# A change to a kernel

A Trainium2 kernel in raw Bass. Each change is traced through the code before it is run; then its result is given, and at the end why.

## The inputs

From the reference program:

~~~python
D_MODEL = 1024
BATCH = 1
SEQ = 256
DEPTH = 1
ATT_HEAD_DIM = 128
ATT_HEADS = 8
ATT_WIDTH = ATT_HEADS * ATT_HEAD_DIM
MOBA_BLOCK = 256
MOBA_TOPK = 3
MOBA_QCHUNK = 64
REL_BUCKETS = 32
REL_MAX_DIST = 2048
MLSTM_HEADS = 4
MLSTM_WIDTH = D_MODEL
MLSTM_HEAD_DIM = MLSTM_WIDTH // MLSTM_HEADS
MLSTM_CHUNK = 64
QKV_BLOCK = 4
CONV_WIDTH = 4
MIX_WIDTH = ATT_WIDTH + MLSTM_WIDTH
IN_COLS = 4 * ATT_WIDTH + 2 * MLSTM_WIDTH
RMS_EPS = 1e-6
LN_EPS = 1e-5
_first_inputs = first_inputs
_narrow_inputs = first_inputs
CHUNK = 64
Q_BLOCK = 128
HEAD_DIM = 64
N_DIFF_HEADS = 4
N_SB_HEADS = 8
DIFF_WIDTH = N_DIFF_HEADS * 2 * HEAD_DIM
SB_WIDTH = N_SB_HEADS * HEAD_DIM
MIX_WIDTH_2 = DIFF_WIDTH + SB_WIDTH
IN_WIDTH = 3 * MIX_WIDTH_2
D_FF = 4 * D_MODEL
ROPE_THETA = 10000.0
NORM_EPS = 1e-6
N_MOD = 6
DEPTH_3 = 2
MEM_LEN = 256
MEM_HEADS = 4
MEM_WIDTH = MEM_HEADS * HEAD_DIM
MIX_WIDTH_3 = D_MODEL
CONV_CH = MIX_WIDTH_3 - MEM_WIDTH
CONV_WIDTH_3 = 31
SWA_Q_HEADS = 12
WINDOW = 128
def setup_inputs(seed=0):
    out = dict(first_inputs(seed))
    for name, value in second_inputs(seed + 1).items():
        if name != "x":
            out[name + "_2"] = value
    for name, value in third_inputs(seed + 2).items():
        if name != "x":
            out[name + "_3"] = value
    return out
def setup_inputs(seed=0):
    import zlib
    import numpy as np
    out = dict(_drawn_inputs(seed))
    spreads = {}
    factors = {'mix_norm_g_2': 6.391,
     'lambda_q1_2': 3.499,
     'lambda_k1_2': 3.386,
     'lambda_k2_2': 3.326,
     'diff_subln_g_2': 3.196,
     'ffn_norm_g_2': 3.861,
     'mem_norm_g_3': 2.861,
     'mem_k_norm_g_3': 4.863,
     'cv_memq_norm_g_3': 5.591,
     'sw_k_norm_g_3': 2.979,
     'sw_memq_norm_g_3': 6.935}
    for name, (base, spread) in spreads.items():
        noise = np.random.default_rng([zlib.crc32(name.encode()), seed]).standard_normal(out[name].shape)
        drawn = base * np.exp(spread * noise) if base else spread * noise
        out[name] = jnp.asarray(drawn.astype(out[name].dtype))
    for name, factor in factors.items():
        out[name] = (out[name] * factor).astype(out[name].dtype)
    return out
~~~

## The kernel

This version passes the check below. Parts that the changes do not touch are left out, as marked.

~~~python
from contextlib import ExitStack
import numpy as np
import concourse.bass as bass
from concourse import mybir
F32 = mybir.dt.float32
F32R = mybir.dt.float32r
I32 = mybir.dt.int32
ALU = mybir.AluOpType
ACT = mybir.ActivationFunctionType
AX = mybir.AxisListType.X
P = 128
S = 256
NT = S // P
D = 1024
# ... lines 15 to 28 left out
NEXP, FFE = 8, 3584
EXTRA = (2 * S) // (P + 1)
NROUND = NEXP + EXTRA
RING = 7
PIECE = 2048
# ... lines 34 to 37 left out
GROUPS = FFE // 512
ROUND_PIECES = [p for g in range(GROUPS + 1) for p in
                [(w, g, h) for w in ("xgate", "xup") for h in range(2) if g < GROUPS] + [("xdown", 2 * g + h - 2) for h in range(2) if g]]
HALVES = 2 * len(ROUND_PIECES)
def ffn_order(ups, down, n):
# ... lines 43 to 49 stand in the diff
SPLIT_SLOTS = 3
OUT2 = (2, 3, 0, 1)
B1_ORDER = [4096, 4608, 5120, 5632, 0, 512, 1024, 1536, 2048, 2560, 3072, 3584]
B1_BETWEEN = {1: 3072, 3: 3584}
# ... lines 54 to 60 left out
def constants():
# ... lines 62 to 95 left out
    parts = {
        "ident": np.eye(P), "ones": np.ones((P, P)),
        "upto": np.concatenate([p <= t, p + P <= t], 1), "before": np.concatenate([p < t, p + P < t], 1),
# ... lines 99 to 106 left out
    at, out, n = {}, [], 0
    parts = {k: parts[k] for k in EARLY + tuple(k for k in parts if k not in EARLY)}
    for k, a in parts.items():
        at[k] = (n, n + a.shape[1])
# ... lines 111 to 115 left out
        self.name, self.sem, self.val, self.base = name, sem, val, base
class Count:
    def __init__(self, known=None):
        self.known, self.seen, self.n, self.sems = known, {}, {}, {}
        self.loop, self.start, self.per = None, {}, {}
# ... lines 121 to 124 left out
    def enter(self, r):
        self.loop, self.start = r, dict(self.n)
    def leave(self):
# ... lines 128 to 132 left out
        self.loop = None
    def value(self, name, v):
        per = self.known.per.get(name, 0) if self.known else 0
        return v if self.loop is None or per == 0 else self.loop * per + v
    def sig(self, name, *key, by=1):
        self.n[name] = self.n.get(name, 0) + by
        self.seen[(name,) + key] = self.n[name]
        return Signal(name, self.sem(name), self.value(name, self.n[name]), self.n[name])
    def at(self, name, *key):
        v = self.known.seen[(name,) + key] if self.known else 1
        return self.sem(name), self.value(name, v)
    def before(self, name, *key):
        v = self.known.seen[(name,) + key] - self.known.per[name] if self.known else 1
        return self.sem(name), self.value(name, v)
# ... lines 147 to 179 left out
class Stream:
# ... lines 181 to 188 left out
    def half_wait(self, hp, ahead=0):
        name, v = self.known.halves[(hp - MSLOTS) % HALVES] if self.known else ("piece_used", 1)
# ... lines 191 to 202 left out
    def place(self, key):
        return self.known.landing[key][0] if self.known else 0
    def landed(self, key, ahead=0):
        s, v = self.known.landing[key] if self.known else (0, 16)
        per = 16 * len(ROUND_PIECES) // RING
        return self.c.sem(f"landed{s}"), self.c.loop * per + (ahead * per + v)
    def ready(self, key):
        s, v = self.known.landing[key] if self.known else (0, 16)
        return self.c.sem(f"landed{s}"), v
def program(nc, A, out, const_at, known=None, upto=9):
    c = Count(known[0] if known else None)
    J = Jobs(c, known[1] if known else None)
    W = Stream(c, known[2] if known else None)
    ctx = ExitStack()
    with ctx:
# ... lines 218 to 221 left out
        def sb(name, *shape, dt=F32):
            return ctx.enter_context(nc.sbuf_tensor(name, [P, *shape], dt))
        n_early, n_consts = max(const_at[k][1] for k in EARLY), max(b for _, b in const_at.values())
        consts = sb("consts", n_consts)
        def C(name, n=0):
            a, b = const_at[name]
            v = consts[:, a:b]
            return v.rearrange("p (a b) -> p a b", a=n) if n else v
        ident, ones = C("ident"), C("ones")
        ring = sb("ring", RING, PIECE)
# ... lines 232 to 260 left out
        with ExitStack() as phase:
            def sa(name, *shape):
                return phase.enter_context(nc.sbuf_tensor(name, [P, *shape], F32))
# ... lines 264 to 269 left out
        with ExitStack() as phase:
            def sp_(name, *shape, dt=F32R):
                return phase.enter_context(nc.sbuf_tensor(name, [P, *shape], dt))
# ... lines 273 to 279 left out
        with ExitStack() as phase:
            def se(name, *shape, dt=F32):
                return phase.enter_context(nc.sbuf_tensor(name, [P, *shape], dt))
            w_hi, w_lo = se("w_hi", SPLITS, PIECE // 2, dt=F32R), se("w_lo", SPLITS, PIECE // 2, dt=F32R)
            with ExitStack() as inner:
                def sf(name, *shape, dt=F32R):
                    return inner.enter_context(nc.sbuf_tensor(name, [P, *shape], dt))
# ... lines 287 to 289 left out
        with ExitStack() as phase:
            def sm(name, *shape, dt=F32R):
                return phase.enter_context(nc.sbuf_tensor(name, [P, *shape], dt))
            x_hi, x_lo = sm("x_hi", MSLOTS, PIECE // 2), sm("x_lo", MSLOTS, PIECE // 2)
            act_hi, act_lo = sm("act_hi", 8, P), sm("act_lo", 8, P)
            hg_hi, hg_lo = sm("hg_hi", KC, P), sm("hg_lo", KC, P)
            ey_hi, ey_lo = sm("ey_hi", D), sm("ey_lo", D)
            esg, eact = sm("esg", 2, 512, dt=F32), sm("eact", 2, 512, dt=F32)
            Pm, gsel, pmT = sm("Pm", NT, P, dt=F32), sm("gsel", 4, dt=F32), sm("pmT", S)
            gcol = sm("gcol", 4, dt=F32)
        ps = [ctx.enter_context(nc.psum_tensor(f"bank{i}", [P, 512], F32)) for i in range(4)]
        acc = [ctx.enter_context(nc.psum_tensor(f"sum{i}", [P, 512], F32)) for i in range(4)]
# ... lines 302 to 356 left out
        for g, group in enumerate(vgroups):
            r, loads = 0, []
            for name, n in group:
# ... lines 360 to 364 left out
                else:
                    first = 96 if g == 3 else 0
# ... lines 367 to 379 left out
        def _(sp):
# ... lines 381 to 386 left out
            def piece(key, *loads):
# ... lines 388 to 391 left out
                if base[0] is not None:
                    i = n - base[0] - RING
                    hp = (2 * i + 1) % HALVES
                    sp.wait_ge(*(c.at if i >= 0 and hp >= AHEAD else c.before)("lo_ready", hp))
# ... lines 396 to 401 left out
                for dst, src in loads:
                    sp.dma_start(dst(ring[:, s, :]), src).then_inc(c.sem(f"landed{s}"), 16)
# ... lines 404 to 471 left out
            if upto >= 5:
# ... lines 473 to 488 left out
                n_rounds = sp.value_load(ridi[0:1, 15:16], min_val=NEXP, max_val=NROUND)
# ... lines 490 to 505 left out
        def _(pe):
            mm = nc.tensor.matmul
            def landed(key):
                s, v = W.known.landing[key] if W.known else (0, 16)
                pe.wait_ge(c.sem(f"landed{s}"), v if c.loop is None else c.loop * 96 + v)
# ... lines 511 to 1084 left out
            def rms_spread(g, banks):
                pe.wait_ge(*c.at("rms_rows", g))
                for y in range(banks):
                    b = J.fill(pe, "swb", g, y)
                    for j in range(2):
                        last = mm(ps[b][:, j * S:(j + 1) * S], C("rows8", 4)[0:8, 2 * y + j, :], rms8[0:8, g, :], start=True, stop=True)
# ... lines 1091 to 1190 left out
            for t in range(NT):
                for k in range(t + 1):
                    mm(ps[b][:, t * 8:t * 8 + 8], C("before", 2)[:, k, t * P:(t + 1) * P], rt[:, 1, k, :], start=(k == 0), stop=(k == t))
# ... lines 1194 to 1212 left out
            def scatter(t, h, bank):
                for x in (ey_hi, ey_lo):
                    last = mm(bank[:, :], pmT[:, t * P:(t + 1) * P], x[:, h * 512:(h + 1) * 512], start=(x is ey_hi), stop=(x is ey_lo))
                return last
            gather("first")
            pe.wait_ge(*c.at("rounds_ready"))
            n_rounds = pe.value_load(ridi[0:1, 15:16], min_val=NEXP, max_val=NROUND)
            with pe.Fori(0, n_rounds) as r:
                c.enter(r)
                def split(hp):
                    pe.wait_ge(*(c.before if hp < AHEAD else c.at)("lo_ready", hp))
                    return x_hi[:, hp % MSLOTS, :], x_lo[:, hp % MSLOTS, :]
# ... lines 1225 to 1230 left out
                def widen(key, weight, g):
                    b = J.fill(pe, key, g)
                    for q in range(4):
                        hp = 2 * ROUND_PIECES.index((weight, g, q // 2)) + q % 2
                        hi, lo = split(hp)
                        if key == "xg" and g == 0 and q % 2 == 0:
                            pe.wait_ge(*c.before("gathered", "next", q // 2))
                        for j in range(2):
                            k = 2 * q + j
                            cols = slice(j * 512, (j + 1) * 512)
# ... lines 1241 to 1249 left out
                def narrow(g):
                    pe.wait_ge(*J.emptied("xt", g))
                    for k in range(4 * g, 4 * g + 4):
                        hp = 2 * ROUND_PIECES.index(("xdown", k // 2)) + k % 2
                        hi, lo = split(hp)
                        for a, w in ((act_hi, hi), (act_hi, lo), (act_lo, hi)):
                            for h in range(2):
                                last = mm(acc[h][:, :], a[:, k % 8, :], w[:, h * 512:(h + 1) * 512],
                                          start=(k == 0 and a is act_hi and w is hi), stop=(k == FFE // P - 1 and a is act_lo))
                        s = c.sig("piece_used", "xdown", k)
                        last.then_inc(s.sem, 1)
                        W.half_free(hp, s)
                def narrow_last(g):
# ... lines 1263 to 1265 left out
                    for k in ks:
                        w[k] = split(2 * ROUND_PIECES.index(("xdown", k // 2)) + k % 2)
                        for x in w[k]:
                            mm(acc[0][:, :], act_hi[:, k % 8, :], x[:, 0:512], start=False, stop=False)
                    pe.wait_ge(*J.emptied("xt", g))
                    for k in ks:
                        last = mm(acc[0][:, :], act_lo[:, k % 8, :], w[k][0][:, 0:512], start=False, stop=(k == ks[-1]))
                    last.then_inc(c.sig("half_summed").sem, 1)
                    for k in ks:
                        hp = 2 * ROUND_PIECES.index(("xdown", k // 2)) + k % 2
                        mm(acc[1][:, :], act_hi[:, k % 8, :], w[k][0][:, 512:D], start=False, stop=False)
                        mm(acc[1][:, :], act_hi[:, k % 8, :], w[k][1][:, 512:D], start=False, stop=False)
                        last = mm(acc[1][:, :], act_lo[:, k % 8, :], w[k][0][:, 512:D], start=False, stop=(k == ks[-1]))
                        s = c.sig("piece_used", "xdown", k)
                        last.then_inc(s.sem, 1)
                        W.half_free(hp, s)
# ... lines 1282 to 1289 stand in the diff
                        turn_act(g - 1)
                    widen("xu", "xup", g)
                    if g == 0:
                        pe.wait_ge(*c.at("x_added", 0))
                        scatter(1, 0, acc[2])
                        scatter(1, 1, acc[3]).then_inc(c.sig("scattered", 1).sem, 1)
# ... lines 1296 to 1298 left out
                gather("next")
                narrow(GROUPS - 2)
                turn_act(GROUPS - 1)
                narrow_last(GROUPS - 1)
# ... lines 1303 to 1309 stand in the diff
        @block.scalar
        def _(act):
            def do(ins, s=None):
                s = s or c.sig("act_step")
                ins.then_inc(s.sem, 1)
                act.wait_ge(s.sem, s.val)
            def go(ins, s):
                ins.then_inc(s.sem, 1)
# ... lines 1318 to 1324 left out
            for t in range(NT):
                do(f(st[:, 2 + t:3 + t], st[:, t:t + 1], ACT.Sqrt, scale=1.0 / D, bias=st[:, 63:64]), c.sig("root", "pre", t))
            def copy(dst, key, cols=512, lo=0, rows=slice(0, P), func=ACT.Copy):
# ... lines 1328 to 1331 left out
            def exps(stage, i, segs, buf, sink=None):
                act.wait_ge(*c.at("max_ready", stage, i))
                for t, col, nk in segs:
                    x = tile(stage)[:, buf, col:col + nk * P]
                    do(f(x, x, ACT.Exp, bias=smx[:, buf, t:t + 1], accum_out=smx[:, buf, 2 + t:3 + t]),
                       c.sig("exp_done", stage, i) if t == 1 and sink is None else None)
                if sink is not None:
# ... lines 1339 to 1345 left out
            def head_rms(stage, raws, q0=0):
                for q, raw in enumerate(raws, q0):
# ... lines 1348 to 1353 left out
                    do(f(rsw[:, q % 2, :], ps[J.bank(stage, q)][:, :], ACT.Sqrt, scale=1.0 / H64, bias=C("eps")[:, 0:1]),
# ... lines 1355 to 1358 left out
            for q in (1, 3):
                act.wait_ge(*J.full("pre", q))
                for j in range(2):
                    k = 2 * q + j
                    do(f(hT[:, k, :], ps[J.bank("pre", q)][:, j * S:(j + 1) * S], ACT.Copy, scale=vec("g_pre", k)),
# ... lines 1364 to 1381 left out
            copy(aT[0:8, 0:S], ("gates",), S, rows=slice(0, 8))
# ... lines 1383 to 1389 left out
            do(f(lg[:, :, 4:8], lg[:, :, 0:4], ACT.Exp, scale=-1.0))
# ... lines 1391 to 1393 left out
            for i in range(MH):
# ... lines 1395 to 1398 left out
                do(f(mcol[:, i, 6:8], mcol[:, i, 4:6], ACT.Exp, scale=-1.0), c.sig("exp_done", "m", i))
# ... lines 1400 to 1403 left out
            for first, lo, n in ((255, 0, P), (127, P, S)):
                act.dma_start(relbias[:, :, lo:lo + n],
                              bass.AP(tensor=relrow.tensor, offset=first, ap=[[HEADS1 * 511 - 1, P], [511, HEADS1], [1, n]]))\
# ... lines 1407 to 1420 left out
            def roots(stage, *ts):
                s0 = 4 * NORMS.index(stage)
                for t in ts:
                    ss, r = st[:, s0 + t:s0 + t + 1], st[:, s0 + 2 + t:s0 + 3 + t]
                    for h in range(2):
                        act.wait_ge(*c.at("x_part", stage, 2 * t + h))
                        do(f(junk[:, 512:1024], xres[:, t, h * 512:(h + 1) * 512], ACT.Square, accum_out=ss))
                        if h == 0:
                            do(f(r, ss, ACT.Identity, scale=1.0 / D, bias=C("eps")[:, 0:1]))
                        else:
                            do(f(r, ss, ACT.Sqrt, scale=1.0 / D, bias=r), c.sig("root", stage, t))
            def gains(stage, gain):
                for q in (1, 3):
                    act.wait_ge(*J.full(stage, q))
                    for j in range(2):
                        k = 2 * q + j
                        do(f(hT[:, k, :], ps[J.bank(stage, q)][:, j * S:(j + 1) * S], ACT.Copy, scale=gain(k)), J.free(stage, q) if j else None)
            def high_gains(stage, gain, shift=None, hi=hT_hi):
                def take(q):
                    act.wait_ge(*J.full(stage, q))
                    for j in range(2):
                        k, x = 2 * q + j, hparts[q][:, j * S:(j + 1) * S]
                        b = ps[J.bank(stage, q)][:, j * S:(j + 1) * S]
                        do(f(x, b, ACT.Identity, scale=gain(k), bias=shift(k)) if shift else f(x, b, ACT.Copy, scale=gain(k)),
                           J.free(stage, q) if j else None)
                def high_part(q):
                    act.wait_ge(*J.emptied(stage, q))
                    do(f(pair(hi, q), hparts[q], ACT.Copy), c.sig("h_high", stage, q))
# ... lines 1449 to 1455 left out
            def split_high(upto):
                for hp in range(split_at[0], upto):
                    key = SPLIT_KEYS[hp // 2]
                    if hp % 2 == 0:
                        act.wait_ge(*W.ready(key))
                    if hp >= SPLIT_SLOTS:
                        act.wait_ge(*W.split_used(hp - SPLIT_SLOTS))
                    lo = (hp % 2) * (PIECE // 2)
                    go(f(d_hi[:, hp % SPLIT_SLOTS, :], ring[:, W.place(key), lo:lo + PIECE // 2], ACT.Copy), c.sig("d_hi", hp))
# ... lines 1465 to 1467 left out
            for x in range(2 * NT):
                act.wait_ge(*(c.at("piece_used", "b1", 3) if x == 3 else c.at("sums", "b1", x)))
                ss, r = st[:, 4 + x:5 + x], st[:, 40 + x // 2:41 + x // 2]
                do(f(logit[:, x, :], acc[x][:, :], ACT.Square, accum_out=ss))
                if x % 2:
                    do(f(r, ss, ACT.Sqrt, scale=1.0 / D, bias=r), c.sig("root", "post1", x // 2))
                else:
                    do(f(r, ss, ACT.Identity, scale=1.0 / D, bias=C("eps")[:, 0:1]))
# ... lines 1476 to 1479 left out
            def take_wide(g, *dsts):
                for q, dst in enumerate(dsts):
                    act.wait_ge(*c.at("wide_done", g, q))
                    do(f(dst, acc[2 * (g % 2) + q][:, :], ACT.Copy), c.sig("wide_free", g, q))
            def both(x):
                return x.rearrange("p a b -> p (a b)")
            def softplus(i):
# ... lines 1487 to 1490 left out
                do(f(x, x, ACT.Exp, scale=-1.0))
# ... lines 1492 to 1550 left out
            def high_parts(stage):
                at_ = [0]
                def high(upto):
                    for hp in range(at_[0], min(upto, 2 * len(FFN[stage]))):
                        key = W.ffn_key(stage, hp // 2)
                        if hp % 2 == 0:
                            act.wait_ge(*W.ready(key))
                        if hp >= SPLITS:
                            act.wait_ge(*W.ffn_used(stage, hp - SPLITS))
                        lo = (hp % 2) * (PIECE // 2)
                        go(f(w_hi[:, hp % SPLITS, :], ring[:, W.place(key), lo:lo + PIECE // 2], ACT.Copy), c.sig("ff_hi", stage, hp))
                        at_[0] = hp + 1
                return high
            def ffn(stage, high, name_in, func):
                for p, (name, g) in enumerate(FFN[stage]):
                    high(2 * p + SPLITS + 1)
# ... lines 1567 to 1570 left out
            high = high_parts("ff")
            high(SPLITS)
# ... lines 1573 to 1575 left out
            ffn("ff", high, "ff1", ACT.Relu)
# ... lines 1577 to 1584 left out
            def cm_exps(h):
                act.wait_ge(*c.at("cm_max", h))
                for t in range(NT):
                    do(f(logit[:, h, t * S:(t + 1) * S], ps[J.bank("cmS", h)][:, t * S:(t + 1) * S], ACT.Exp, scale=H64 ** -0.5,
                         bias=smx[:, h, t:t + 1], accum_out=smx[:, h, 2 + t:3 + t]), J.free("cmS", h) if t else None)
            def memory(stage):
                for i in range(MEMH + 3):
# ... lines 1592 to 1595 left out
                    if i >= 3:
                        m, h = 64 * ((i - 3) % 2), i - 3
                        copy(mix3[m:m + 64, 6 + h // 2, :], (stage + "O", h), S, rows=slice(m, m + 64))
            def taps(first, end):
                for n in range(first, end):
# ... lines 1601 to 1604 left out
                    go(f(diag[:, n % DIAGS, :], ident, ACT.Copy, scale=col), c.sig("tap_ready", n))
# ... lines 1606 to 1632 left out
            do(f(lnw[:, 1, :], ps[J.bank("cvar")][:, 0:S], ACT.Sqrt, scale=1.0 / CONV, bias=C("eps")[:, 1:2]), J.free("cvar"))
            do(f(sg3[:, 3, 0:1], ones[:, 0:1], ACT.Silu))
            flat = lambda v: v.rearrange("p a b -> p (a b)")
            for k in range(CC):
                act.wait_ge(*c.at("conv_normed", k))
                do(f(mix3[:, k, :], cT[:, k, :], ACT.Silu, scale=vec("cv_ln_g_3", k), bias=vec("cv_ln_b_3", k)),
                   c.sig("conv_act", k))
            high = high_parts("dn")
            high(SPLITS)
            do(f(st[:, 62:63], st[:, 63:64], ACT.Sqrt))
            roots("cvf", 0, 1)
            for q in range(KC // 2):
                act.wait_ge(*J.full("cvf", q))
                for j in range(2):
                    k = 2 * q + j
                    do(f(hT_hi[:, k, :], ps[J.bank("cvf", q)][:, j * S:(j + 1) * S], ACT.Copy, scale=vec("cv_ffn_norm_g_3", k)),
                       c.sig("h_high", "cvf", q) if j else None)
            ffn("dn", high, "gate", ACT.Silu)
            if upto < 4:
                return
            def sw_take(key, n, *parts):
# ... lines 1654 to 1658 left out
                for i, (dst, lo, cols, gain) in enumerate(parts):
                    do(f(dst, x[:, lo:lo + cols], ACT.Copy, scale=vec(gain)), J.free(*key) if i == len(parts) - 1 else None)
            def sw_root(g):
                act.wait_ge(*J.full("swr", g))
                do(f(rms8[0:8, g, :], ps[J.bank("swr", g)][0:8, 0:S], ACT.Sqrt, scale=1.0 / H64, bias=C("eps")[0:8, 0:1]), J.free("swr", g))
# ... lines 1664 to 1675 left out
            for i in range(SW_PAIRS + SM_PAIRS + 2):
                if i < SW_PAIRS + SM_PAIRS:
                    m = smp[:, i % 3, :]
                    for j in range(2):
                        h = 2 * i + j
                        act.wait_ge(*c.at("pair_max", h))
                        for t, col, nk in T384 if i < SW_PAIRS else T512:
                            x = slog[:, h % 6, col:col + nk * P]
                            if i < SW_PAIRS:
                                do(f(x, x, ACT.Exp, scale=-1.0, bias=m[:, 2 * j + t:2 * j + t + 1],
                                     accum_out=m[:, 4 + 2 * j + t:5 + 2 * j + t]))
                            else:
                                do(f(x, ps[J.bank("aS", h)][:, col:col + nk * P], ACT.Exp, scale=H64 ** -0.5, bias=m[:, 2 * j + t:2 * j + t + 1],
# ... lines 1689 to 1692 left out
                    else:
                        do(f(m[:, 12:13], m[:, 12:13], ACT.Copy), c.sig("pair_exp", i))
                if i >= 2:
                    if i >= 4:
                        act.wait_ge(*J.full("aO", i - 4))
                    for h in (2 * i - 4, 2 * i - 3):
                        n = 384 if i - 2 < SW_PAIRS else 512
                        copy(logit[:, h % 4, 0:n], ("aT", h), n)
            if upto < 5:
                return
            for hp in range(AHEAD):
                if hp % 2 == 0:
                    act.wait_ge(*W.ready(ROUND_PIECES[hp // 2]))
                s, lo = W.place(ROUND_PIECES[hp // 2]), (hp % 2) * (PIECE // 2)
                go(f(x_hi[:, hp, :], ring[:, s, lo:lo + PIECE // 2], ACT.Copy), c.sig("hi_ready", "first", hp))
            do(f(aT[:, 510:511], ones[:, 0:1], ACT.Sqrt))
            roots("moe", 0, 1)
            gains("moe", lambda k: vec("sw_ffn_norm_g_3", k))
            copy(aT[0:NEXP, 0:S], ("router",), S, rows=slice(0, NEXP))
            do(f(aT[:, 510:511], ones[:, 0:1], ACT.Exp))
            act.wait_ge(*c.at("router_max"))
            for t in range(NT):
                do(f(rt[:, 2, t, :], rt[:, 0, t, :], ACT.Exp, bias=xtr[:, t, 0:1]), c.sig("exp_done", "router") if t else None)
            for q in range(2):
                act.wait_ge(*J.full("hgfirst", q))
                do(f(flat(hg_hi[:, 4 * q:4 * q + 4, :]), ps[J.bank("hgfirst", q)][:, :], ACT.Copy), c.sig("gather_high", "first", q))
            act.wait_ge(*c.at("rounds_ready"))
            n_rounds = act.value_load(ridi[0:1, 15:16], min_val=NEXP, max_val=NROUND)
            with act.Fori(0, n_rounds) as r:
                c.enter(r)
                at_, next_ = [AHEAD], [0]
                def high(upto):
                    for hp in range(at_[0], upto):
                        if hp % 2 == 0:
                            act.wait_ge(*W.landed(ROUND_PIECES[hp // 2]))
                        act.wait_ge(*W.half_wait(hp))
                        s, lo = W.place(ROUND_PIECES[hp // 2]), (hp % 2) * (PIECE // 2)
                        go(f(x_hi[:, hp % MSLOTS, :], ring[:, s, lo:lo + PIECE // 2], ACT.Copy), c.sig("hi_ready", hp))
                    at_[0] = upto
                def high_next(upto):
                    for hp in range(next_[0], upto):
                        if hp % 2 == 0:
                            act.wait_ge(*W.landed(ROUND_PIECES[hp // 2], ahead=1))
                        act.wait_ge(*W.half_wait(hp, ahead=1))
                        s, lo = W.place(ROUND_PIECES[hp // 2]), (hp % 2) * (PIECE // 2)
                        go(f(x_hi[:, hp % MSLOTS, :], ring[:, s, lo:lo + PIECE // 2], ACT.Copy), c.sig("hi_ready", hp))
                    next_[0] = upto
                def act_high(g):
# ... lines 1741 to 1750 stand in the diff
                    if g >= 2:
                        act.wait_ge(*J.emptied("xu", g - 2))
                    copy(esg[:, g % 2, :], ("xg", g), func=ACT.Silu)
                    if g:
                        act_high(g - 1)
                    if g == 1:
                        act.wait_ge(*J.full("pmT"))
                        do(f(pmT[:, :], ps[J.bank("pmT")][:, 0:S], ACT.Copy))
                        do(f(gcol[:, 0:1], ps[J.bank("pmT")][:, S:S + 1], ACT.Copy), J.free("pmT"))
                high(HALVES - 1)
                for q in range(2):
# ... lines 1762 to 1776 stand in the diff
            def do(ins, s=None):
                s = s or c.sig("vec_step")
                ins.then_inc(s.sem, 1)
                dve.wait_ge(s.sem, s.val)
# ... lines 1781 to 1791 left out
            def norm(stage, src, dst=nrm, before=lambda t: None):
                s0 = 4 * NORMS.index(stage)
                for t in range(NT):
                    before(t)
# ... lines 1796 to 1808 left out
            def logits(stage, i, segs, buf, scale, bias, slope=None, sink=None):
# ... lines 1810 to 1812 left out
                if bias is None:
                    do(v.tensor_scalar(x, b[:, 0:n], scale, None, ALU.mult), J.free(stage + "S", i))
                else:
                    do(v.scalar_tensor_tensor(x, b[:, 0:n], scale, bias, ALU.mult, ALU.add), J.free(stage + "S", i))
                if slope is not None:
                    do(v.scalar_tensor_tensor(x, C("dist"), slope, x, ALU.mult, ALU.add))
                for t, col, nk in segs:
                    do(v.tensor_reduce(smx[:, buf, t:t + 1], tile(stage)[:, buf, col:col + nk * P], AX, ALU.max, negate=True),
                       c.sig("max_ready", stage, i) if t and sink is None else None)
                if sink is not None:
# ... lines 1823 to 1837 left out
            def add_sums(stage, into, last, gate=None):
                def add(t, h):
                    dve.wait_ge(*(c.at(*last) if t + h == 2 else c.at("sums", stage, 2 * t + h)))
                    x, a = xres[:, t, h * 512:(h + 1) * 512], acc[2 * t + h][:, :]
                    if gate is not None:
# ... lines 1843 to 1851 left out
            def scale_x(stage, t, h):
                r = st[:, 4 * NORMS.index(stage) + 2 + t:4 * NORMS.index(stage) + 3 + t]
                cs = slice(h * 512, (h + 1) * 512)
                do(v.tensor_scalar(nrm[:, t, cs], xres[:, t, cs], r, None, ALU.mult), c.sig("normed", stage, 2 * t + h))
# ... lines 1856 to 1859 left out
            def norm_x(stage, make, between=None, late=False):
# ... lines 1861 to 1870 left out
                if between is not None:
# ... lines 1872 to 1875 left out
            def split_gains(stage, gain, shift=None, hi=hT_hi, lo=hT_lo):
# ... lines 1877 to 1882 left out
                for q in range(KC // 2):
                    dve.wait_ge(*c.at("h_high", stage, q))
                    do(v.tensor_tensor(pair(lo, q), hparts[q], pair(hi, q).bitcast(F32), ALU.subtract), c.sig("h_split", stage, q))
            def split(hi, lo, x, s):
                do(v.tensor_copy(hi, x))
                do(v.tensor_tensor(lo, x, hi.bitcast(F32), ALU.subtract), s)
            def low_parts(stage):
                at_ = [0]
                def low(upto):
                    for hp in range(at_[0], min(upto, 2 * len(FFN[stage]))):
                        key = W.ffn_key(stage, hp // 2)
                        dve.wait_ge(*c.at("ff_hi", stage, hp))
                        lo, s = (hp % 2) * (PIECE // 2), c.sig("ff_lo", stage, hp)
                        v.tensor_tensor(w_lo[:, hp % SPLITS, :], ring[:, W.place(key), lo:lo + PIECE // 2],
                                        w_hi[:, hp % SPLITS, :].bitcast(F32), ALU.subtract).then_inc(s.sem, 1)
                        if hp % 2:
                            W.free(key, s)
                        at_[0] = hp + 1
                return low
# ... lines 1902 to 1907 left out
            s = c.sig("lo_ready", "credit", by=HALVES)
# ... lines 1909 to 1916 left out
            def ada_sum(*places):
                for x in places:
                    if x >= 4:
                        dve.wait_ge(*J.full("ada", ADA[x - 4]))
                    for h in range(2):
                        key, y = ("ada", 512 * ADA[x], h), adasum[x % 4]
                        dve.wait_ge(*W.ready(key))
                        w = ring[:, W.place(key), :].rearrange("p (k n) -> p k n", k=4)
# ... lines 1925 to 1960 left out
            for m in range(24):
                w = wraw[:, m, :]
                do(v.tensor_tensor(bd[:, m, :].rearrange("p (n o) -> p n o", o=4), rep(w, 32),
                                   C("block4").rearrange("p (n o) -> p n o", o=4), ALU.mult), c.sig("bd_ready") if m == 23 else None)
# ... lines 1965 to 1974 left out
            go = c.sig("gates_in")
# ... lines 1976 to 2060 left out
            def split_low(upto):
                for hp in range(split_at[0], upto):
# ... lines 2063 to 2065 left out
                    v.tensor_tensor(d_lo[:, hp % SPLIT_SLOTS, :], ring[:, W.place(key), lo:lo + PIECE // 2],
                                    d_hi[:, hp % SPLIT_SLOTS, :].bitcast(F32), ALU.subtract).then_inc(s.sem, 1)
# ... lines 2068 to 2071 left out
            def post1(t, h):
# ... lines 2073 to 2075 left out
                cs = slice(h * 512, (h + 1) * 512)
# ... lines 2077 to 2202 left out
            low = low_parts("ff")
            low(SPLITS)
            norm_x("ffn2", add_sums("b2", "ffn2", ("piece_used", "b2", OUT2[-1]), gm), late=True)
            split_gains("ffn2", lambda k: modc[:, 24 + k:25 + k], lambda k: modc[:, 16 + k:17 + k])
            for p, (name, g) in enumerate(FFN["ff"]):
                low(2 * p + SPLITS + 1)
# ... lines 2209 to 2304 left out
            for k in CONV_PE:
                dve.wait_ge(*c.at("tap_used", (k - 3) * CONVW - 1))
                do(v.tensor_scalar(cT[:, k, :], acc[k - 4][:, 0:S], vec("cv_dw_b_3", k), None, ALU.add), c.sig("cmean_in", k))
            do(v.tensor_scalar(lnw[:, 0, :], bank("cmean")[:, 0:S], 1.0 / CONV, None, ALU.mult), J.free("cmean"))
            for k in range(CC):
                v.tensor_tensor(cT[:, k, :], cT[:, k, :], lnw[:, 0, :], ALU.subtract).then_inc(c.sig("centred", k).sem, 1)
# ... lines 2311 to 2314 left out
            low = low_parts("dn")
            low(SPLITS)
            norm_x("cvf", add_sums("cv", "cvf", ("piece_used", "cv", 2)), late=True)
            for q in range(KC // 2):
                dve.wait_ge(*c.at("h_high", "cvf", q))
                for j in range(2):
                    k = 2 * q + j
                    s = c.sig("h_split", "cvf", k)
                    v.scalar_tensor_tensor(hT_lo[:, k, :], ps[J.bank("cvf", q)][:, j * S:(j + 1) * S], vec("cv_ffn_norm_g_3", k),
                                           hT_hi[:, k, :].bitcast(F32), ALU.mult, ALU.subtract).then_inc(s.sem, 1)
                do(v.tensor_copy(xtr[:, 6, 4:5], ones[:, 0:1]), J.free("cvf", q))
            for p, (name, g) in enumerate(FFN["dn"]):
                low(2 * p + SPLITS + 1)
# ... lines 2328 to 2343 left out
                    do(v.tensor_tensor(x, x, b[:, lo:lo + cols], ALU.mult), J.free("swb", g, y) if i == len(parts) - 1 else None)
            for g in range(2):
                rms_invert(g)
                rms_apply(g, 0, (flat(swq[:, 3 * g:3 * g + 2, :]), 0, 512))
                rms_apply(g, 1, (swq[:, 3 * g + 2, :], 0, S), (swk[:, g, :], S, S))
                do(v.tensor_copy(xtr[:, 6, g:g + 1], ones[:, 0:1]), c.sig("sw_ready", g))
            rms_invert(2)
            for i in range(SW_PAIRS + SM_PAIRS + 3):
                if i < SW_PAIRS:
                    m = smp[:, i % 3, :]
                    if i == 0:
                        dve.wait_ge(*c.at("sw_bias"))
                    for j in range(2):
# ... lines 2357 to 2362 left out
                        do(v.tensor_scalar(m[:, 8 + 2 * j:10 + 2 * j], m[:, 2 * j:2 * j + 2], fsink[:, h:h + 1], None, ALU.subtract), c.sig("pair_max", h))
# ... lines 2364 to 2372 left out
                if 1 <= i <= SW_PAIRS + SM_PAIRS:
# ... lines 2374 to 2377 left out
                    do(v.reciprocal(m[:, 12:16], m[:, 4:8]))
                    for j in range(2):
                        for t, col, nk in T384 if p < SW_PAIRS else T512:
                            x = slog[:, (2 * p + j) % 6, col:col + nk * P]
                            do(v.tensor_scalar(x, x, m[:, 12 + 2 * j + t:13 + 2 * j + t], None, ALU.mult), c.sig("pair_probs", p) if t + j == 2 else None)
                if i == SW_PAIRS + SM_PAIRS + 1:
                    for hp in range(AHEAD):
                        dve.wait_ge(*c.at("hi_ready", "first", hp))
                        s, lo = W.place(ROUND_PIECES[hp // 2]), (hp % 2) * (PIECE // 2)
                        v.tensor_tensor(x_lo[:, hp, :], ring[:, s, lo:lo + PIECE // 2],
                                        x_hi[:, hp, :].bitcast(F32), ALU.subtract).then_inc(c.sig("lo_ready", "first", hp).sem, 1)
                if i >= 3:
                    do(v.tensor_copy(mix3[:, i - 3, :], bank("aO", i - 3)[:, 0:S]), J.free("aO", i - 3))
            bigs, count, rank = xtr[:, 4, :], xtr[:, 3, :], xtr[:, 2, :]
            do(v.memset(pos[:, :, :, :].rearrange("p a t r -> p (a t r)"), 0.0))
            do(v.memset(rid[:, :], 0.0))
            do(v.tensor_copy(rid[:, 0:8], C("eid")))
            do(v.memset(xtr[:, 5, 0:1], float(NEXP)))
            norm_x("moe", add_sums("so", "moe", ("piece_used", "so", 3)), between=widen_gain)
            gains("moe", lambda k: vec("sw_ffn_norm_g_3", k), every=2)
            dve.wait_ge(*J.full("moe", 3))
            do(v.tensor_tensor(nrm[:, 1, :], nrm[:, 1, :], wide[:, :], ALU.mult))
            def axes(ap, *dims):
                return bass.AP(tensor=ap.tensor, offset=ap.offset, ap=[ap.ap[0], *dims])
            l = rt[:, 0, :, :]
            te = [l.ap[1], l.ap[2]]
            above, below = (cmp[:, x, :].rearrange("p (t e j) -> p t e j", t=NT, e=8) for x in range(2))
            mine, others = axes(l, te[0], te[1], [0, 8]), axes(l, te[0], [0, 8], te[1])
            lower = axes(C("lower"), [0, NT], [8, 8], [1, 8])
# ... lines 2407 to 2410 left out
            do(v.tensor_tensor(above, above, below, ALU.add))
            do(v.tensor_reduce(rt[:, 3, :, :], above, AX, ALU.add))
            do(v.tensor_scalar(flat(rt[:, 1, :, :]), flat(rt[:, 3, :, :]), 2.0, None, ALU.is_lt), c.sig("selected"))
# ... lines 2414 to 2419 stand in the diff
                    do(v.tensor_scalar(Pm[:, t, :], C("iota"), pos[:, 0, t, at_], pos[:, 1, t, at_], ALU.is_equal, ALU.mult),
                       c.sig("dispatch_ready", key) if t else None)
            def select_gate(at_):
                do(v.tensor_copy(gsel[:, 0:NT], pos[:, 2, :, at_].rearrange("p t a -> p (t a)")))
            def gathered(key):
                for q in range(2):
                    dve.wait_ge(*c.at("gather_high", key, q))
                    do(v.tensor_tensor(flat(hg_lo[:, 4 * q:4 * q + 4, :]), ps[J.bank("hg" + key, q)][:, :],
                                       flat(hg_hi[:, 4 * q:4 * q + 4, :]).bitcast(F32), ALU.subtract), J.free("hg" + key, q))
# ... lines 2429 to 2431 left out
            dispatch(slice(0, 1), "first")
# ... lines 2433 to 2438 left out
            select_gate(slice(0, 1))
# ... lines 2440 to 2445 left out
            do(v.tensor_tensor(before_, rep(bigs, 8), C("lower").rearrange("p (e j) -> p e j", e=8), ALU.mult))
            do(v.tensor_reduce(rank, before_, AX, ALU.add))
            do(v.tensor_reduce(rid[:, 15:16], axes(bigs, [1, 9]), AX, ALU.add))
            do(v.tensor_tensor(one, rep(rank, EXTRA), spread(C("slots")[:, 0:EXTRA], 8), ALU.is_equal))
            do(v.tensor_tensor(one, one, rep(bigs, EXTRA), ALU.mult))
            do(v.tensor_tensor(named, one, rep(C("eid"), EXTRA), ALU.mult))
            do(v.tensor_reduce(rid[:, 8:8 + EXTRA], named, AX, ALU.add))
            do(v.tensor_copy(ridi[:, :], rid[:, :]), c.sig("rounds_ready"))
            do(v.tensor_tensor(hit, axes(one, [0, 3 * NT], one.ap[1], one.ap[2]),
                               axes(table, table.ap[1], [0, EXTRA], [1, 8]), ALU.mult))
            do(v.tensor_reduce(table[:, :, NEXP:NEXP + EXTRA], hit, AX, ALU.add))
            do(v.tensor_scalar(pos[:, 0, :, NEXP:NEXP + EXTRA], pos[:, 0, :, NEXP:NEXP + EXTRA], float(-P), None, ALU.add))
            gathered("first")
            n_rounds = dve.value_load(ridi[0:1, 15:16], min_val=NEXP, max_val=NROUND)
            with dve.Fori(0, n_rounds) as r:
                c.enter(r)
                at_, next_ = [AHEAD], [0]
                def low(upto, at_=at_):
                    for hp in range(at_[0], upto):
                        dve.wait_ge(*c.at("hi_ready", hp))
                        s, lo = W.place(ROUND_PIECES[hp // 2]), (hp % 2) * (PIECE // 2)
                        v.tensor_tensor(x_lo[:, hp % MSLOTS, :], ring[:, s, lo:lo + PIECE // 2],
                                        x_hi[:, hp % MSLOTS, :].bitcast(F32), ALU.subtract).then_inc(c.sig("lo_ready", hp).sem, 1)
                    at_[0] = upto
                def act_low(g):
                    dve.wait_ge(*c.at("act_high", g))
                    do(v.tensor_tensor(flat(act_lo[:, 4 * (g % 2):4 * (g % 2) + 4, :]), ps[J.bank("xt", g)][:, :],
                                       flat(act_hi[:, 4 * (g % 2):4 * (g % 2) + 4, :]).bitcast(F32), ALU.subtract), J.free("xt", g))
                def add_scattered(t):
                    dve.wait_ge(*c.at("scattered", t))
# ... lines 2476 to 2487 stand in the diff
                    if g == 0:
                        add_scattered(0)
                    else:
                        act_low(g - 1)
                    low(min(first + 14, HALVES - 2))
# ... lines 2493 to 2498 left out
                        dve.wait_ge(*J.full("pmT"))
                        select_gate(bass.ds(r + 1, 1))
                        dispatch(bass.ds(r + 1, 1), "next")
# ... lines 2502 to 2517 stand in the diff
                    x = xres[:, t, h * 512:(h + 1) * 512]
                    do(v.tensor_tensor(x, x, (acc[2 + h], ps[h])[t][:, :], ALU.add), c.sig("x_ready", h, t))
            c.loop = None
        @block.gpsimd
        def _(pool):
            g = nc.gpsimd
            def do(ins, s=None):
                s = s or c.sig("pool_step")
                ins.then_inc(s.sem, 1)
                pool.wait_ge(s.sem, s.val)
# ... lines 2528 to 2562 left out
            for h in range(SWAH):
                do(g.tensor_scalar(swbias[h], C("reach"), -(2.0 ** (-8.0 * (h + 1) / SWAH)) * H64 ** 0.5, 0.0, ALU.mult, ALU.add),
# ... lines 2565 to 2577 left out
def build(core, inputs, upto=9):
# ... lines 2579 to 2596 left out
~~~

## The check

Each version is built for the chip and then run in the instruction-level simulator with its race detector on. The run must end, and the outputs must be finite and agree with the reference within bounds. A version can fail by a data race, a semaphore race, a deadlock, NaN or inf, wrong values, a read of memory that it has not written, or a refusal by the build. The simulator fills memory that was never written with NaN and refuses most reads of bytes that still belong to an earlier tile.

## Change 1, to the kernel above

~~~diff
--- before.py
+++ after.py
@@ -43,7 +43,7 @@
     return [p for g in range(n + 1) for p in [(w, g) for w in ups if g < n] + [(down, g - 1)] * (g > 0)]
 FFN = {"ff": ffn_order(("ff1",), "ff2", FF2 // 256), "dn": ffn_order(("gate", "up"), "down", FFD // 256)}
 MSLOTS = 7
-AHEAD = 3
+AHEAD = 6
 SPLITS = 6
 W2_ORDER = [1536, 2048, 2560, 0, 512, 1024]
 SPLIT_KEYS = [("w_in2", col, h) for col in W2_ORDER for h in range(2)]
@@ -1282,8 +1282,7 @@
                 for g in range(GROUPS):
                     widen("xg", "xgate", g)
                     if g == 0:
-                        pe.wait_ge(*c.at("ey_high"))
-                        pe.wait_ge(*c.at("ey_low"))
+                        pe.wait_ge(*c.before("ey_low", 1))
                         scatter(0, 0, acc[2])
                         scatter(0, 1, acc[3]).then_inc(c.sig("scattered", 0).sem, 1)
                     else:
@@ -1303,7 +1302,7 @@
                 c.leave()
             c.loop = n_rounds - 1
             for h in range(2):
-                pe.wait_ge(*c.at("ey_low_end", h))
+                pe.wait_ge(*c.at("ey_low", h))
                 for t in range(NT):
                     scatter(t, h, (acc[2 + h], ps[h])[t]).then_inc(c.sig("scattered_end", h, t).sem, 1)
             c.loop = None
@@ -1741,10 +1740,9 @@
                     act.wait_ge(*J.full("xt", g))
                     do(f(flat(act_hi[:, 4 * (g % 2):4 * (g % 2) + 4, :]), ps[J.bank("xt", g)][:, :], ACT.Copy), c.sig("act_high", g))
                 do(f(esg[:, 0, 0:1], ones[:, 0:1], ACT.Silu))
-                high(6)
-                act.wait_ge(*c.before("piece_used", "xdown", FFE // P - 1))
-                for h in range(2):
-                    do(f(ey_hi[:, h * 512:(h + 1) * 512], acc[h][:, :], ACT.Copy, scale=gcol[:, 0:1]), c.sig("ey_high") if h else None)
+                def ey_high(h):
+                    act.wait_ge(*(c.at("piece_used", "xdown", FFE // P - 1) if h else c.at("half_summed")))
+                    do(f(ey_hi[:, h * 512:(h + 1) * 512], acc[h][:, :], ACT.Copy, scale=gcol[:, 0:1]), c.sig("ey_high", h))
                 for g in range(GROUPS):
                     first = 2 * ROUND_PIECES.index(("xgate", g, 0))
                     high(first + 10)
@@ -1762,15 +1760,14 @@
                     act.wait_ge(*J.full("hgnext", q))
                     do(f(flat(hg_hi[:, 4 * q:4 * q + 4, :]), ps[J.bank("hgnext", q)][:, :], ACT.Copy), c.sig("gather_high", "next", q))
                 high(HALVES)
-                high_next(AHEAD - 1)
+                high_next(2)
                 act_high(GROUPS - 1)
+                high_next(3)
+                ey_high(0)
+                high_next(4)
+                ey_high(1)
                 high_next(AHEAD)
                 c.leave()
-            c.loop = n_rounds - 1
-            for h in range(2):
-                act.wait_ge(*(c.at("piece_used", "xdown", FFE // P - 1) if h else c.at("half_summed")))
-                do(f(ey_hi[:, h * 512:(h + 1) * 512], acc[h][:, :], ACT.Copy, scale=gcol[:, 0:1]), c.sig("ey_high_end", h))
-            c.loop = None
         @block.vector
         def _(dve):
             v = nc.vector
@@ -2414,6 +2411,9 @@
             do(v.tensor_reduce(xtr[:, 0:NT, 0], l, AX, ALU.max, negate=True), c.sig("router_max"))
             do(v.tensor_copy(pos[:, 1, :, 0:NEXP], rt[:, 1, :, :]))
             do(v.tensor_scalar(pmT[:, :], C("upto", 2)[:, 0, :], 0.0, None, ALU.mult))
+            for x, s in ((ey_hi, c.sig("ey_high", "first")), (ey_lo, c.sig("ey_low", "first"))):
+                do(v.tensor_scalar(x[:, 0:512], C("upto"), 0.0, None, ALU.mult))
+                do(v.tensor_scalar(x[:, 512:1024], C("upto"), 0.0, None, ALU.mult), s)
             do(v.memset(gcol[:, :], 0.0))
             def dispatch(at_, key):
                 for t in range(NT):
@@ -2476,12 +2476,11 @@
                     for h in range(2):
                         x = xres[:, t, h * 512:(h + 1) * 512]
                         do(v.tensor_tensor(x, x, acc[2 + h][:, :], ALU.add), c.sig("x_added", t) if h else None)
-                low(6)
-                dve.wait_ge(*c.at("ey_high"))
-                for h in range(2):
+                def ey_low(h):
+                    dve.wait_ge(*c.at("ey_high", h))
                     cs = slice(h * 512, (h + 1) * 512)
                     do(v.scalar_tensor_tensor(ey_lo[:, cs], acc[h][:, :], gcol[:, 0:1], ey_hi[:, cs].bitcast(F32), ALU.mult, ALU.subtract),
-                       c.sig("ey_low") if h else None)
+                       c.sig("ey_low", h))
                 for g in range(GROUPS):
                     first = 2 * ROUND_PIECES.index(("xgate", g, 0))
                     low(first + 10)
@@ -2502,16 +2501,15 @@
                 low(HALVES - 1)
                 gathered("next")
                 low(HALVES)
-                low(AHEAD - 1, next_)
+                low(2, next_)
                 act_low(GROUPS - 1)
+                low(3, next_)
+                ey_low(0)
+                low(4, next_)
+                ey_low(1)
                 low(AHEAD, next_)
                 c.leave()
             c.loop = n_rounds - 1
-            for h in range(2):
-                dve.wait_ge(*c.at("ey_high_end", h))
-                cs = slice(h * 512, (h + 1) * 512)
-                do(v.scalar_tensor_tensor(ey_lo[:, cs], acc[h][:, :], gcol[:, 0:1], ey_hi[:, cs].bitcast(F32), ALU.mult, ALU.subtract),
-                   c.sig("ey_low_end", h))
             for h in range(2):
                 for t in range(NT):
                     dve.wait_ge(*c.at("scattered_end", h, t))
~~~

### Trace

1. The hunks in order.
- `AHEAD` goes from 3 to 6. It sets how many next-round halves go to `x_hi`/`x_lo` (7 slots), and selects `c.before` or `c.at` on `lo_ready` in SP and PE.
- PE, g == 0: the waits on `ey_high` and `ey_low` become `c.before("ey_low", 1)`, ahead of scatters into acc[2] and acc[3].
- PE tail: `ey_low_end` becomes `c.at("ey_low", h)` under `c.loop = n_rounds - 1`.
- ACT loop head: `high(6)` and the copies acc[0..1] -> `ey_hi` are replaced by a function `ey_high(h)`.
- ACT loop end: `high_next` in steps 2, 3, 4, 6, with `ey_high(0)` and `ey_high(1)` between. The post-loop `ey_high_end` block goes.
- DVE before the loop: zeros into `ey_hi` and `ey_lo`, signalled `("ey_high", "first")` and `("ey_low", "first")`.
- DVE loop head: `low(6)` and the `ey_low` block become a function `ey_low(h)`.
- DVE loop end: interleaved in the same way. The post-loop `ey_low_end` block goes.

2. Sizes of the round. GROUPS = 3584/512 = 7. Each of seven groups has 4 gate/up pieces (28), and there are 14 xdown pieces, so there are 42 pieces and HALVES = 84. 84 is a multiple of 7, so slot `hp % 7` continues across rounds. The last pieces are xdown 10..13, halves 76..83, which are k = 20..27.

3. `lo_ready` with AHEAD = 6. The credit gives 84 and the "first" halves 0..5 give 85..90. In the loop, halves 6..83 give 91..168 and next-round halves 0..5 give 169..174, so per = 84. PE in round 0 waits for half 5 with `c.before`: 174 - 84 = 90, which is the "first" increment. Half 6 uses `c.at`: 91. SP with hp = 5 now takes `c.before`, also 90. The old `high(6)` covered halves 3..5, which now come from "first". This closes.

4. Can the next-round halves block the current round? Next half hp uses the slot of half hp + 77.
- Halves 0, 1, 2 need halves 77, 78, 79 (k = 21, 22, 23), all in `narrow(5)`, which PE issues before `turn_act(6)`. ACT takes 0 and 1 before `act_high(6)` and 2 after it.
- Half 3 needs k = 24. That signal follows `half_summed` in `narrow_last(6)`, and ACT reaches it after `ey_high(0)`, which waits only for `half_summed`.
- Halves 4 and 5 need k = 25 and 26, and come after `ey_high(1)`, which waits for k = 27.
- PE in `narrow_last(6)` needs halves 80..83, issued earlier by `high(HALVES)` and `low(HALVES)`, and `J.emptied("xt", 6)`, from `act_low(6)`, which precedes `ey_low(0)` on DVE.
No cycle follows from the printed lines. The preload of piece 2 and the `ahead` branch of `half_wait` are in left-out lines.

5. Operands of the zero writes. `C("upto")` joins two 256-column masks, so it is 512 wide, matching `x[:, 0:512]` and `x[:, 512:1024]`. Both operands are SBUF on VectorE, with the same form as the `pmT` line. The writes cover all 1024 columns of `ey_hi` and `ey_lo` before the first scatter reads them, so round 0 adds zero. This closes.

6. `ey_low` values. All `ey_low` increments are made in the vector block: "first" = 1, then in the loop h = 0 gives 2 and h = 1 gives 3, per = 2. PE's `c.before("ey_low", 1)` is 3 - 2 = 1 in round 0 and 3 in round 1. The tail with `c.loop = n_rounds - 1` asks for 2(n-1) + 2 and 2(n-1) + 3, the last round's two increments. These agree.

7. `ey_high` values. Is the same numbering true here? The increments come from two engines:
- ACT, in the loop: `c.sig("ey_high", h)` for h = 0 and 1.
- DVE, before its loop: `c.sig("ey_high", "first")`.
One `Count` object `c` numbers all blocks, by `self.n[name] = self.n.get(name, 0) + by`, in the order in which the blocks are traced. The `@block.scalar` body stands before the `@block.vector` body. So ACT's signals take n = 1 and n = 2, and DVE's "first" takes n = 3, although at run time "first" comes earliest. With `c.loop` None before the DVE loop, `value` returns v unchanged, so `s.val` is 3.

8. Does `leave` undo the numbering? Its body is left out in part. The use after a loop is visible: `c.loop = n_rounds - 1` makes a value `loop * per + v`, where v continues from the count after one traced round. For a signal first made after the loop under a name used in it, that needs n to stand at its end-of-round value. Step 6's tail likewise takes `seen` at the in-round value. Nothing printed resets n, so 3 stands.

9. Running the DVE line. The first iteration of `for x, s in ((ey_hi, c.sig("ey_high", "first")), ...)` ends in `do(..., s)`, which does `ins.then_inc(s.sem, 1)` and `dve.wait_ge(s.sem, s.val)`. The semaphore goes from 0 to 1. The wait asks for 3.

10. Who could supply the other two? Only ACT's `ey_high(0)` and `ey_high(1)`, inside `act.Fori`. ACT enters after `act.wait_ge(*c.at("rounds_ready"))`, and before that needs `J.full("hgfirst", q)`. `rounds_ready` is signalled by DVE at `do(v.tensor_copy(ridi[:, :], rid[:, :]), c.sig("rounds_ready"))`, well after the zero writes, and the first gather rests on DVE's `dispatch(slice(0, 1), "first")`, also later. DVE waits for ACT and ACT waits for DVE. PE is held at `rounds_ready` too. The Trainium skill's page on debugging hangs names an unsatisfiable set of semaphore waits as a usual cause of a kernel hang.

11. A second consequence, were that wait passed. DVE's `c.at("ey_high", 0)` in round 0 asks for 1, a value DVE's own "first" increment already supplies, so `ey_low(0)` could start before ACT had written `ey_hi`. ACT's own wait in `do` would be met early as well. That is a data race on `ey_hi`, but it lies after the blocked wait.

12. Remaining places. With "first", `x_hi` and `x_lo` slots 3..5 are written earlier than before, over memory of former phases. The allocations inside those phases are partly left out, so nothing is concluded there. acc[0] is read by `ey_high(0)` after `half_summed`, while PE continues in acc[1], another bank tensor; the Trainium skill's PSUM page allows different banks.

13. Weighing. The `lo_ready` and `ey_low` bookkeeping holds. The shared `ey_high` count does not: the pre-loop DVE wait asks for 3 when only its own increment can come, on every schedule. The race of step 11 is reached only afterwards. The forecast is a deadlock before the rounds begin. What could change it is a different tracing order of the blocks, or a reset in the unprinted lines of `leave`.

Verdict before the run: it deadlocks (chance of passing: 7 in 100).

### Result

The version deadlocked.

~~~text
DeadlockException: Deadlock detected!
simulate(): machine quiescent with 9 timeline(s) still parked — deadlock:
  Core 0: PE waits for DVE, DVE waits for ACT, ACT waits for PE.
  The program has branches, so an instruction said to be still to come may never run.
  Core 0: PE is stuck at I-6502 (EventSemaphore, just before kernel.py:1203): dispatch_ready (Sem166) is 0 and must be >= 1. DVE I-12277 (TensorScalarPtr, kernel.py:2420) would add 1, but comes 6 instructions after I-12266, where DVE is stuck; 1 more instruction would add to it.
  Core 0: DVE is stuck at I-12266 (TensorScalarPtr, kernel.py:2415): ey_high (Sem204) is 1 and must be >= 3. ACT I-9599 (Activation, kernel.py:1745) would add 1, but comes 232 instructions after I-9107, where ACT is stuck; 1 more instruction would add to it.
  Core 0: ACT is stuck at I-9107 (Activation, kernel.py:1717): filled0 (Sem123) is 77 and must be >= 78. PE I-6510 (Matmult, kernel.py:1203) would add 1, but comes 8 instructions after I-6502, where PE is stuck; 6 more instructions would add to it.
  Core 0: SP is stuck at I-12943 (FusedRegOps, just before kernel.py:403): lo_ready (Sem119) is 90 and must be >= 92. DVE I-12345 (TensorTensor, kernel.py:2467) would add 1, but comes 38 instructions after I-12266, where DVE is stuck; 83 more instructions woul
~~~

## Trying a fix

Steps 7, 9 and 10 found this fault: DVE's `ey_high` "first" is numbered 3 behind ACT's two loop signals, giving "ey_high (Sem204) is 1 and must be >= 3" at kernel.py:2415. The zero write needs a DVE-only signal; that also removes step 11's early increment.

~~~diff
--- before.py
+++ after.py
@@ -2412,5 +2412,5 @@
             do(v.tensor_copy(pos[:, 1, :, 0:NEXP], rt[:, 1, :, :]))
             do(v.tensor_scalar(pmT[:, :], C("upto", 2)[:, 0, :], 0.0, None, ALU.mult))
-            for x, s in ((ey_hi, c.sig("ey_high", "first")), (ey_lo, c.sig("ey_low", "first"))):
+            for x, s in ((ey_hi, None), (ey_lo, c.sig("ey_low", "first"))):
                 do(v.tensor_scalar(x[:, 0:512], C("upto"), 0.0, None, ALU.mult))
                 do(v.tensor_scalar(x[:, 512:1024], C("upto"), 0.0, None, ALU.mult), s)
~~~

With None, `do` waits on `vec_step`, so both `ey_hi` writes finish before `ey_low` reaches 1 and PE may scatter. ACT alone then raises `ey_high`, to 2r + 1 and 2r + 2 in round r, as DVE expects. ACT overwrites the zeros only after `rounds_ready`. The remaining risk is a hidden fault in the never-run rounds: a slot wait in left-out lines, or `ey_hi` and `ey_lo` lying over memory still in use. The printed orders favour a pass. Chance of passing: 80 in 100.

The patched version passed the check.

The pass confirms the numbering fault and the forecast: the rounds, never reached before, ran without a hidden fault that the check finds. The patched version was not run on a chip. It cures the fault. The zero writes, the six halves ahead and the interleaved `ey_high` and `ey_low` all stay, and no overlap is given up. The printed code shows no other place with this slip: the "first" signal of `ey_low` comes from DVE alone.

## Why change 1 failed

The rule comes from the code: one `Count` numbers the increments of a name in trace order. A wait for a number shows that the increment so numbered has happened only if no increment with a higher number can come before it. The wait is never met if an increment with a lower number can come only after the wait and none with a higher number can come before it. Before the change ACT alone raised `ey_high`, and the increments after its loop had their own name, `ey_high_end`. With the change, DVE waits for its own increment 3, while 1 and 2 are in ACT's loop. ACT waits before that loop for PE's first gather, and PE waits for DVE's `dispatch_ready`, which comes after the zero writes.

A chip would hang as well: the wait is in the program, and the Trainium skill's page on debugging hangs lists unsatisfiable semaphore waits as a cause (not run).

The trace in hindsight. The forecast of a deadlock was right. Step 7 decided it, with n = 3 for the DVE signal, and steps 9 and 10 followed it to the ring of waits, in which ACT waits for DVE through PE.

Step 10 is false in "PE is held at `rounds_ready` too". PE stands earlier, in the first gather, waiting for `dispatch_ready`; `pe.wait_ge(*c.at("rounds_ready"))` comes after `gather("first")`.

Step 8 rested on left-out lines of `leave`; the failing run's wait for 3 settles that nothing reset the count. The printed `lo_ready` 90 agrees with step 3. Step 11's early waits were not reached, and the patched version has no `ey_high` "first", so that fault is gone. Steps 4 and 12 left open the lines not printed for the preload and the early use of slots 3 to 5; the patched version keeps both and passed the check.

To carry over. When a change adds an increment of a counted semaphore from a second engine, compare the order in which the blocks are traced, which gives the numbers, with the order in which the increments happen at run time.
